# A change to a kernel

A Trainium2 kernel in raw Bass. Each change is traced through the code before it is run; then its result is given, and at the end why.

## The inputs

From the reference program:

~~~python
D_MODEL = 1024
BATCH = 1
SEQ = 256
DEPTH = 1
POOL_WINDOWS = (2, 4, 8, 16)
POOL_WIDTH = D_MODEL // 2
POOL_GROUP = POOL_WIDTH // len(POOL_WINDOWS)
HEAD_DIM = 64
N_HEADS = (D_MODEL // 2) // HEAD_DIM
N_KV_HEADS = 2
ATTN_WIDTH = N_HEADS * HEAD_DIM
KV_WIDTH = N_KV_HEADS * HEAD_DIM
WINDOW = 128
BLOCK = 128
ROPE_THETA = 500000.0
ROT_DIM = HEAD_DIM // 4
MIX_WIDTH = POOL_WIDTH + ATTN_WIDTH
IN_WIDTH = POOL_WIDTH + ATTN_WIDTH + 2 * KV_WIDTH
D_FF = 2816
EPS = 1e-6
NEG_INF = -1e30
CHUNK = 64
Q_BLOCK = 128
N_MEM = 256
SSD_HEADS = 16
SSD_HEAD_DIM = 64
SSD_D_INNER = SSD_HEADS * SSD_HEAD_DIM
SSD_GROUPS = 4
SSD_STATE = 128
SSD_CONV = 4
SSD_XBC = SSD_D_INNER + 2 * SSD_GROUPS * SSD_STATE
MLA_HEADS = 16
MLA_Q_RANK = 384
MLA_KV_RANK = 256
MLA_NOPE = 64
MLA_ROPE = 32
MLA_V = 64
ROPE_THETA_2 = 10000.0
MIX_WIDTH_2 = SSD_D_INNER + MLA_HEADS * MLA_V
IN_SSD = SSD_D_INNER + SSD_XBC + SSD_HEADS
IN_MLA = MLA_Q_RANK + MLA_KV_RANK + MLA_ROPE
MEM_HEADS = 4
def setup_inputs(seed=0):
    out = dict(first_inputs(seed))
    for name, value in second_inputs(seed + 1).items():
        if name != "x":
            out[name + "_2"] = value
    return out
def setup_inputs(seed=0):
    import zlib
    import numpy as np
    out = dict(_drawn_inputs(seed))
    spreads = {}
    factors = {'sinks': 5.391,
     'ffn2_post': 3.181,
     'norm_mix_w_2': 4.384,
     'ssd_conv_b_2': 8.0,
     'ssd_norm_w_2': 6.729,
     'mla_q_norm_w_2': 8.0,
     'mla_kv_norm_w_2': 8.0,
     'norm_memx_w_2': 8.0,
     'norm_mem_w_2': 8.0,
     'norm_ffn_w_2': 6.183,
     'ffn_conv_b_2': 26.319,
     'norm_final_w_2': 22.069,
     'ssd_d_2': 24.293}
    for name, (base, spread) in spreads.items():
        noise = np.random.default_rng([zlib.crc32(name.encode()), seed]).standard_normal(out[name].shape)
        drawn = base * np.exp(spread * noise) if base else spread * noise
        out[name] = __import__('jax').numpy.asarray(drawn.astype(out[name].dtype))
    for name, factor in factors.items():
        out[name] = (out[name] * factor).astype(out[name].dtype)
    return out
~~~

## The kernel

This version passes the check below. Parts that the changes do not touch are left out, as marked.

~~~python
from contextlib import ExitStack
import numpy as np
import concourse.bass as bass
from concourse import mybir
F32 = mybir.dt.float32
F32R = mybir.dt.float32r
BF16 = mybir.dt.bfloat16
I32 = mybir.dt.int32
ACT = mybir.ActivationFunctionType
ALU = mybir.AluOpType
AX = mybir.AxisListType
P = 128
TT = 2
S = TT * P
D = 1024
KT = D // P
DFF = 2816
EPS = 1e-6
# ... lines 19 to 21 left out
HEADS, HD = 8, 64
# ... lines 23 to 26 left out
QK = NOPE + ROPE
# ... lines 28 to 32 left out
MEMH, MEMD = 4, 256
FC = 256
NCH = DFF // FC
RING = 3
UW = 2048
# ... lines 38 to 51 left out
NORMS = [("f0", (1024,)), ("win", (1024,)), ("wa", (512,)), ("wp", (512,)), ("f1", (1024,)), ("in2", (1024,)),
         ("mla", (QR, KVR)), ("out_ssd", (256,) * 4), ("out_mla", None), ("mk", (1024,)),
         ("mq", (1024,)), ("mo", None), ("f2", (1024,))]
NIDX = {n: i for i, (n, _) in enumerate(NORMS)}
BY_TILE = ("f0", "win", "wa", "f1", "in2", "f2")
X_TILES = ("f0", "win", "f1", "in2", "f2")
TILE_ENDS = ("f0", "wout", "f1", "mo", "f2")
SCALE_FIRST = ("wa", "wp", "out_ssd", "mk", "mq")
SLOT0 = {"wp": 4}
GROUPS = [("mla", g, (1, 2), 4, MV) for g in range(4)] + [("mem", g, (2, 2), 2, MEMD) for g in range(2)]
# ... lines 62 to 67 stand in the diff
                         ("mla_q_norm_w_2", 0, 3), ("mla_kv_norm_w_2", 0, 2), ("g_pool", 0, 4),
                         ("g_attn", 0, 4), ("ssd_norm_w_2", 0, 8),
                         ("ssd_conv_w_2", 1, 64), ("ssd_conv_b_2", 1, 16)]:
# ... lines 71 to 80 left out
def col(name):
    if name == "ffn1_pre":
        return COL_F0
    t, r, _ = ROWS[name]
    return COL_AT[t] + r
C_ID, C_TRI, C_GT, C_BAND, C_MASK, C_FREQ = 0, 128, 256, 384, 384 + 4 * 384, 384 + 4 * 384 + 256
NFREQ = ROT1 // 2 + ROT2 // 2
C_N = C_FREQ + NFREQ
def constants():
# ... lines 90 to 104 left out
    f2 = 1.0 / (THETA2 ** (np.arange(0, ROT2, 2) / ROT2))
# ... lines 106 to 112 left out
def two_blocks(nc, a, consts, mla_rows, out):
    with ExitStack() as ctx:
        def sb(name, shape, dt=F32):
            return ctx.enter_context(nc.sbuf_tensor(name, shape, dt))
        def sem(name):
            return ctx.enter_context(nc.semaphore(name))
        raw = [sb(f"raw{i}", [P, UW]) for i in range(RING)]
        w_hi = [sb(f"w_hi{i}", [P, UW], F32R) for i in range(RING)]
        w_lo = [sb(f"w_lo{i}", [P, UW], F32R) for i in range(RING)]
        X = sb("X", [P, TT, D])
        xs = sb("xs", [P, TT, D])
        xT_hi = sb("xT_hi", [P, KT, S], F32R)
        xT_lo = sb("xT_lo", [P, KT, S], F32R)
        hT_hi = sb("hT_hi", [P, 2, S], F32R)
        hT_lo = sb("hT_lo", [P, 2, S], F32R)
        xd_end = sb("xd_end", [P, D])
        junk = xd_end
        gain_row = sb("gain_row", [P, D])
# ... lines 131 to 139 left out
        post_ssq = sb("post_ssq", [P, TT])
        half_ssq = sb("half_ssq", [P, TT, 2])
        post_rstd = sb("post_rstd", [P, TT])
# ... lines 143 to 156 left out
        p_sum = sb("p_sum", [P, 2, TT, 4])
        rec = sb("rec", [P, 2, TT, 4])
        conv_now = sb("conv_now", [P, 8, 2])
# ... lines 160 to 166 stand in the diff
        arena = sb("arena", [P, 18784])
        def view(at, *dims):
            v = arena[:, at:at + int(np.prod(dims))]
# ... lines 170 to 175 left out
        act_in = view(0, TT, 512)
        conv_y = view(1024, 4, S)
        silu_g = view(2048, 2, 256)
        act_s = view(2560, 2, 256)
# ... lines 180 to 211 left out
        PROB = {"mla": (4448, 9568, 1536), "mem": (12288, 14336, 1024)}
        def prob(gi):
            at, _, n = PROB[GROUPS[gi][0]]
            return view(at + gi % 2 * n, n)
        def prob_T(gi):
            _, at, n = PROB[GROUPS[gi][0]]
            return view(at + gi % 2 * n, n)
        ps = ctx.enter_context(nc.psum_tensor("ps", [P, 8, 512], F32))
        dn = ps[:, 4:8, :].rearrange("p (t h) n -> p t (h n)", t=TT)
# ... lines 221 to 225 left out
        ident = cst[:, C_ID:C_ID + P]
# ... lines 227 to 233 left out
        weights_in = [sem(f"weights_in{i}") for i in range(RING)]
        (rounded, resid, unit_used) = map(sem, ("rounded", "resid", "unit_used"))
        x_in = [sem(f"x_in{t}") for t in range(TT)]
        (small_in, pos_in, ident_in, rows_in, gain_in, mem_in, mask_rows_in, out_written) = map(sem, (
            "small_in", "pos_in", "ident_in", "rows_in", "gain_in", "mem_in", "mask_rows_in", "out_written"))
        (cols_ps, cols_ready, consts_bf, half_ready, exp_warm) = map(sem, (
            "cols_ps", "cols_ready", "consts_bf", "half_ready", "exp_warm"))
        (ang_ready, trig_ready) = map(sem, ("ang_ready", "trig_ready"))
        (ssq_done, rstd_done, scaled, xt_ps, xt_hi, xt_lo) = map(sem, (
            "ssq_done", "rstd_done", "scaled", "xt_ps", "xt_hi", "xt_lo"))
        (gu_ps, silu_done, s_ready, hT_ps, hT_hi_done, hT_lo_done) = map(sem, (
            "gu_ps", "silu_done", "s_ready", "hT_ps", "hT_hi_done", "hT_lo_done"))
# ... lines 246 to 251 stand in the diff
            "post_ssq_done", "post_sum_done", "post_rstd_done", "post_t", "x_half", "x_ready"))
        (z1_act, z1_dve, pool_half, dT_ps, dT_ready, pool_ps, pool_ready) = map(sem, (
            "z1_act", "z1_dve", "pool_half", "dT_ps", "dT_ready", "pool_ps", "pool_ready"))
        (rope1_done, qT1_ps, kT1_ps, qT1_ready, kT1_ready) = map(sem, (
            "rope1_done", "qT1_ps", "kT1_ps", "qT1_ready", "kT1_ready"))
        (sc1_ps, neg1_ready, p1_ready, arg1_ready, sexp1_ready, pT1_ps, pT1_act, pT1_dve, o1_ps, o1_ready) = map(sem, (
            "sc1_ps", "neg1_ready", "p1_ready", "arg1_ready", "sexp1_ready", "pT1_ps", "pT1_act", "pT1_dve", "o1_ps",
            "o1_ready"))
        (wa_factor0, wa_scaled0) = map(sem, ("wa_factor0", "wa_scaled0"))
        (sc_ps, negm_ready, p_ready, pT_ps, pT_ready, o_ps, o_ready) = map(sem, (
            "sc_ps", "negm_ready", "p_ready", "pT_ps", "pT_ready", "o_ps", "o_ready"))
        (in2_act, in2_dve, xbT_ps, conv_first, conv_tap, xbc_ready) = map(sem, (
            "in2_act", "in2_dve", "xbT_ps", "conv_first", "conv_tap", "xbc_ready"))
        (dt_arg, dt_exp, adt_ready, dt_ready, cum_ps, cum_exp, cb_ps, cbm_ready) = map(sem, (
            "dt_arg", "dt_exp", "adt_ready", "dt_ready", "cum_ps", "cum_exp", "cb_ps", "cbm_ready"))
        (off_read, side_added, y0_read, zs_ready) = map(sem, ("off_read", "side_added", "y0_read", "zs_ready"))
        (xs_ps, xs_tok_ready, xdt_ready, skip_ready, xd_end_ready, steps_ready, dm_ps, dm_exp, dm_masked, y_ps,
         off_ps, y_ready) = map(sem, ("xs_ps", "xs_tok_ready", "xdt_ready", "skip_ready", "xd_end_ready",
                                      "steps_ready", "dm_ps", "dm_exp", "dm_masked", "y_ps", "off_ps", "y_ready"))
        (q2_act, q2_dve, kv_ps, kv_act, kv_dve, k_rope_done, k_rope_spread, rope2_done, mT_ps, mT_act,
         mT_dve) = map(sem, ("q2_act", "q2_dve", "kv_ps", "kv_act", "kv_dve", "k_rope_done",
                             "k_rope_spread", "rope2_done", "mT_ps", "mT_act", "mT_dve"))
        (m_act, m_dve, m3_ps, m3_act, m3_dve) = map(sem, ("m_act", "m_dve", "m3_ps", "m3_act", "m3_dve"))
        (act_step, dve_step, pool_step) = map(sem, ("act_step", "dve_step", "pool_step"))
# ... lines 276 to 301 left out
        XU = ["f0", "wout", "f1", "out_ssd", "out_mla", "mo", "f2"]
        POST = ["f0", "wout", "f1", "final"]
        POST_SCALE = {"f0": 2.0, "wout": 1.0, "f1": 2.0, "final": 1.0}
# ... lines 305 to 309 left out
        def half_is_done(engine, name, t, h):
            if t and h:
                engine.wait_ge(unit_used, END[name])
            else:
                engine.wait_ge(half_done, 3 * TILE_ENDS.index(name) + 2 * t + h + 1)
# ... lines 315 to 332 left out
        def _(sp):
# ... lines 334 to 401 left out
            two_row_tiles("mk", a["w_mem_k_2"][0])
            two_row_tiles("mv", a["w_mem_v_2"][0])
            two_row_tiles("mq", a["w_mem_q_2"][0])
# ... lines 405 to 413 stand in the diff
            def link(ins):
                steps_n[0] += 1
                ins.then_inc(act_step, 1)
# ... lines 417 to 419 left out
            def split(k, c=0):
                if isinstance(c, int) and k + 3 * c >= UNITS:
                    return
                n = width(k) if isinstance(c, int) else UW
                act.wait_ge(weights_in[k % RING], 32 * c + 32 * (k // RING + 1))
# ... lines 425 to 434 stand in the diff
                    for i, src in enumerate(mem_parts[name]):
                        n, at = parts[i], COL0.get(name, 0) + sum(parts[:i])
                        for t in tiles:
                            if name in X_TILES:
                                if XS_OF[name]:
                                    act.wait_ge(x_ready, 2 * XS_OF[name] - 1 + t)
                                else:
                                    act.wait_ge(x_in[t], 16)
                            elif name in XS_OF:
                                act.wait_ge(x_ready, 2 * XS_OF[name])
                            dst = xs[:, t, at:at + n]
                            if name == "mk":
                                dst = junk[:, :]
                                act.wait_ge(post_ssq_done, 4 * POST.index("f1") + 4)
                                act.wait_ge(ssq_done, parts_done("out_ssd") + t)
                            act.activation(dst, src[:, t, :], ACT.Square, scale=float(n) ** -0.5,
                                           accum_out=sums_of(name)[:, t, PART0.get(name, 0) + i:PART0.get(name, 0) + i + 1])\
                                .then_inc(ssq_done, 1)
            def turned(name, first, n):
                parts = dict(NORMS)[name]
                for k in range(first, first + n):
                    act.wait_ge(xt_ps, kts(name, min(k // 2 * 2 + 2, kt_of(name))))
                    src = ps[:, TURN_BANK[name] + k // 2, k % 2 * S:k % 2 * S + S]
                    if parts:
                        g = col(GAIN[name]) + k
                        act.activation(xT_hi[:, SLOT0.get(name, 0) + k, :], src, ACT.Copy,
                                       scale=cols[:, g:g + 1]).then_inc(xt_hi, 1)
                    else:
                        act.activation(xT_hi[:, k, :], src, ACT.Copy).then_inc(xt_hi, 1)
# ... lines 464 to 471 stand in the diff
                    act.activation(xT_hi[:, k, t * P:t * P + P], turn_at(name, t, k), ACT.Copy,
                                   scale=cols[:, g:g + 1]).then_inc(xt_hi, 1)
            def norm_by_tile(name):
                for t in range(TT):
                    turned_tile(name, t)
# ... lines 477 to 499 stand in the diff
                j = c if peeled is None else 0
                fc = f * NCH + (peeled if peeled is not None else 2)
                split(k + 2, j)
                if peeled != 0 or conv:
                    split(k + 3, j)
                if peeled == NCH - 1:
                    split(k + 4)
                for t in range(TT):
                    if t == 0:
                        act.wait_ge(gu_ps, j + (fc + 1))
                    else:
                        act.wait_ge(unit_used, 3 * j + (k + 2))
                    if conv:
                        act.activation(act_in[:, t, :], ps[:, t, :], ACT.Copy, scale=rstd[:, t, 0:1]).then_inc(u_ready, 1)
                    else:
                        act.activation(silu_g[:, t, :], ps[:, t, 0:FC], ACT.Silu, scale=rstd[:, t, 0:1]).then_inc(silu_done, 1)
                if peeled == 0 and not conv:
                    split(k + 3, j)
                if peeled == NCH - 1:
# ... lines 519 to 525 stand in the diff
                    for q in range(4):
                        act.activation(conv_y[:, q, :], ps[:, 2 + q // 2, q % 2 * S:q % 2 * S + S], ACT.Identity,
                                       bias=conv_now[:, 6 + q // 2, q % 2:q % 2 + 1],
                                       scale=conv_now[:, 4 + q // 2, q % 2:q % 2 + 1]).then_inc(tap2, 1)
# ... lines 530 to 537 stand in the diff
                        act.wait_ge(end_hT_ps, TT * f + t + 1)
                        act.activation(hT_half(hT_hi, t), hT_half(ps[:, 2, :].rearrange("p (q n) -> p q n", q=2), t),
                                       ACT.Copy).then_inc(end_hT_hi, 1)
                else:
                    act.wait_ge(hT_ps, j + (hT_n(fc) + 1))
                    act.activation(hT_hi[:, :, :].rearrange("p a b -> p (a b)"), ps[:, 2, :],
                                   ACT.Copy).then_inc(hT_hi_done, 1)
            def feed_forward(f, conv):
                name = f"f{f}"
                u = U0[name]
                if f == 0:
                    act.wait_ge(cols_ps, 1)
# ... lines 550 to 557 stand in the diff
                    squares(name, (1,))
                else:
                    norm_by_tile(name)
                rstd_is(name)
                chunk(f, conv, u, 0, 0)
                chunk(f, conv, u + 2, 0, 1)
                with act.Fori(0, NCH - 3) as j:
                    chunk(f, conv, u + 5, j, None)
                if f == 0:
                    act.wait_ge(cols_ps, 2)
                    act.activation(cols[:, 0:NCOLS], ps[:, 3, 0:NCOLS], ACT.Copy).then_inc(cols_ready, 1)
# ... lines 569 to 575 left out
            def exps(gi):
                kind, g, nk, hg, dv = GROUPS[gi]
                scale = {"mla": QK ** -0.5, "mem": MEMD ** -0.5}[kind]
# ... lines 579 to 582 left out
                for t in range(TT):
                    act.wait_ge(negm_ready, 2 * gi + t + 1)
                    n = nk[t] * P
                    for h in range(hg):
                        last = act.activation(prob(gi)[:, at:at + n], banks(0, 3)[:, at:at + n], ACT.Exp,
                                              bias=neg_max[:, b, t, h:h + 1], scale=scale,
                                              accum_out=p_sum[:, b, t, h:h + 1])
# ... lines 590 to 610 left out
            def window_exps(w):
# ... lines 612 to 616 left out
                for i, h in enumerate(heads):
                    c = t * HEADS + h
                    last = act.activation(prob1[w % 2][:, i * n:i * n + n], ps[:, w % 2, i * n:i * n + n], ACT.Exp,
                                          bias=neg1[:, c:c + 1], scale=HD ** -0.5, accum_out=sum1[:, c:c + 1])
# ... lines 621 to 633 left out
            def wa_turned(t):
                act.wait_ge(xt_ps, kts("wa", 4 * t + 4))
                for k in range(4):
                    g = col("g_attn") + k
                    act.activation(xT_hi[:, k, t * P:t * P + P], wa_at(t, k), ACT.Copy,
                                   scale=cols[:, g:g + 1]).then_inc(xt_hi, 1)
# ... lines 640 to 685 left out
            for n in range(5):
# ... lines 687 to 690 left out
                if n < 4:
                    if n >= 2:
                        act.wait_ge(xbT_ps, n - 1)
                    act.activation(xbc_in[n % 2][:, 0, :], ps[:, b, :], ACT.Copy,
                                   scale=rstd[:, 0, 0:1]).then_inc(in2_act, 1)
                else:
                    act.activation(tail[:, 0, 0:512], ps[:, b, :], ACT.Copy,
                                   scale=rstd[:, 0, 0:1]).then_inc(in2_act, 1)
                if n >= 1:
# ... lines 700 to 703 left out
                    for q in range(4):
                        ft = 4 * m + q
                        act.activation(conv_x[:, q, :], ps[:, 4 + m % 2 * 2 + q // 2, q % 2 * S:q % 2 * S + S],
                                       ACT.Identity, bias=cols[:, col("ssd_conv_b_2") + ft:col("ssd_conv_b_2") + ft + 1],
                                       scale=cols[:, col("ssd_conv_w_2") + 48 + ft:col("ssd_conv_w_2") + 49 + ft])\
# ... lines 709 to 714 left out
            act.activation(tail[:, 0, 512:TAILW], ps[:, IN2_BANKS[5], 0:TAILW - 512], ACT.Copy,
                           scale=rstd[:, 0, 0:1]).then_inc(in2_act, 1)
# ... lines 717 to 725 left out
            def z_out(n):
                c, b = IN2_CHUNKS[n], IN2_BANKS[n]
                act.wait_ge(unit_used, in2_unit0(n) + 2)
                for t in range(TT):
                    last = act.activation(zg[:, t, 512 * c:512 * c + 512], ps[:, b + t, :], ACT.Copy,
                                          scale=rstd[:, t, 0:1])
# ... lines 732 to 808 left out
        def _(pool):
# ... lines 810 to 921 left out
            def taps(c, n):
                nc.gpsimd.tensor_copy(conv_now[:, :, :], fcols[:, :, bass.ds(n, 2)]).then_inc(taps_ready, 1)
# ... lines 924 to 929 left out
        def _(dve):
# ... lines 931 to 935 left out
            TTn = nc.vector.tensor_tensor
            STT = nc.vector.scalar_tensor_tensor
            def scale_rows(dst, src, factor):
                return nc.vector.tensor_scalar(dst, src, factor, None, ALU.mult)
            def split(k, c=0):
                if isinstance(c, int) and k + 3 * c >= UNITS:
                    return
                n = width(k) if isinstance(c, int) else UW
# ... lines 944 to 956 stand in the diff
                parts = dict(NORMS)[name]
                if name in SCALE_FIRST:
                    rstd_is(name)
                    at = COL0.get(name, 0)
                    for i, src in enumerate(mem_parts[name]):
                        for t in range(TT):
                            c = PART0.get(name, 0) + i
                            last = nc.vector.tensor_scalar(xs[:, t, at:at + parts[i]], src[:, t, :], rstd[:, t, c:c + 1],
# ... lines 965 to 967 left out
            def turned(name, first, n):
                parts = dict(NORMS)[name]
                for k in range(first, first + n):
# ... lines 971 to 973 left out
                    hi = xT_hi[:, slot, :].bitcast(F32)
                    if parts:
                        g = col(GAIN[name]) + k
                        STT(out=xT_lo[:, slot, :], in0=src, scalar=cols[:, g:g + 1], in1=hi, op0=ALU.mult,
                            op1=ALU.subtract).then_inc(xt_lo, 1)
                    else:
                        TTn(xT_lo[:, k, :], src, hi, ALU.subtract).then_inc(xt_lo, 1)
# ... lines 981 to 983 left out
            def turned_tile(name, t, first=0, n=KT):
                for k in range(first, first + n):
                    if k % 2 == 0:
                        dve.wait_ge(xt_hi, kts(name, t * KT + k + 2))
                    g = col(GAIN[name]) + k
                    STT(out=xT_lo[:, k, t * P:t * P + P], in0=turn_at(name, t, k), scalar=cols[:, g:g + 1],
                        in1=xT_hi[:, k, t * P:t * P + P].bitcast(F32), op0=ALU.mult, op1=ALU.subtract).then_inc(xt_lo, 1)
            def times_gain(name, t):
                i = POST.index(name)
                for h in range(2):
                    n = 4 * i + 2 * t + h + 1
                    dve.wait_ge(post_ssq_done, n)
                    if h:
                        STT(out=post_ssq[:, t:t + 1], in0=half_ssq[:, t, 0:1], scalar=EPS * POST_SCALE[name] ** 2,
                            in1=half_ssq[:, t, 1:2], op0=ALU.add, op1=ALU.add).then_inc(post_sum_done, 1)
                    c = slice(512 * h, 512 * h + 512)
                    TTn(xs[:, t, c], ps[:, 4 + 2 * t + h, :], gain_row[:, c], ALU.mult).then_inc(post_t, 1)
            def into_x(name, t):
                i = POST.index(name)
                dve.wait_ge(post_t, 4 * i + 2 * t + 2)
                dve.wait_ge(post_rstd_done, 2 * i + t + 1)
                for h in range(2):
                    c = slice(512 * h, 512 * h + 512)
                    STT(out=X[:, t, c], in0=xs[:, t, c], scalar=post_rstd[:, t:t + 1], in1=X[:, t, c], op0=ALU.mult,
                        op1=ALU.add).then_inc(x_ready if h else x_half, 1)
            def post_and_norm(name, after):
                dve.wait_ge(gain_in, 16 * (POST.index(name) + 1))
                times_gain(name, 0)
                into_x(name, 0)
                turned_tile(after, 0, 0, 4)
                times_gain(name, 1)
                turned_tile(after, 0, 4, 4)
                into_x(name, 1)
                turned_tile(after, 1)
            def add_to_x(name):
# ... lines 1019 to 1029 stand in the diff
                split(k + 2, j)
                if peeled != 0 or conv:
                    split(k + 3, j)
                if peeled == NCH - 1:
                    split(k + 4)
                if not conv:
                    for t in range(TT):
                        dve.wait_ge(silu_done, 2 * j + (2 * fc + t + 1))
                        STT(out=act_s[:, t, :], in0=ps[:, t, FC:2 * FC], scalar=rstd[:, t, 0:1], in1=silu_g[:, t, :],
                            op0=ALU.mult, op1=ALU.mult).then_inc(s_ready, 1)
                if peeled == 0 and not conv:
                    split(k + 3, j)
                if peeled == NCH - 1:
# ... lines 1043 to 1049 stand in the diff
                        for q in range(4):
                            dve.wait_ge(first_done, 4 * j + (4 * n + (q // 2 * 2 + 1 if tap == 1 else q) + 1))
                            src = ps[:, 2 + q // 2, q % 2 * S:q % 2 * S + S]
                            STT(out=conv_y[:, q, back:S], in0=src[:, 0:S - back],
                                scalar=conv_now[:, 2 * tap + q // 2, q % 2:q % 2 + 1], in1=conv_y[:, q, back:S],
                                op0=ALU.mult, op1=ALU.add).then_inc(tap1 if tap == 1 else tap0, 1)
                    dve.wait_ge(conv_silu, j + (n + 1))
                    TTn(act_s[:, :, :], silu_g[:, :, :], conv_y[:, 2:4, :], ALU.mult).then_inc(conv_s, 1)
                    dve.wait_ge(hT_hi_done, j + (hT_n(fc) + 1))
                    TTn(hT_lo[:, :, :], act_s[:, :, :], hT_hi[:, :, :].bitcast(F32), ALU.subtract).then_inc(hT_lo_done, 1)
                elif peeled == NCH - 1:
                    for t in range(TT):
                        dve.wait_ge(end_hT_hi, TT * f + t + 1)
                        TTn(hT_half(hT_lo, t), hT_half(ps[:, 2, :].rearrange("p (q n) -> p q n", q=2), t),
                            hT_half(hT_hi, t).bitcast(F32), ALU.subtract).then_inc(end_hT_lo, 1)
                else:
                    dve.wait_ge(hT_hi_done, j + (hT_n(fc) + 1))
                    TTn(hT_lo[:, :, :].rearrange("p a b -> p (a b)"), ps[:, 2, :],
                        hT_hi[:, :, :].rearrange("p a b -> p (a b)").bitcast(F32), ALU.subtract).then_inc(hT_lo_done, 1)
            n1 = ROT1 // 2
            def angles():
# ... lines 1071 to 1093 left out
                for part in (c1, c2, 2 * np.pi - c1 - c2):
                    link(STT(out=flat(ang[:, :, :, :]), in0=flat(turns[:, :, :, :]), scalar=-float(part),
                             in1=flat(ang[:, :, :, :]), op0=ALU.mult, op1=ALU.add))
                link(nc.vector.tensor_scalar(flat(ang[:, :, :, :])[:, NA:2 * NA], flat(ang[:, :, :, :])[:, NA:2 * NA],
                                             float(np.pi / 2), None, ALU.add))
                nc.vector.tensor_scalar(flat(ang[:, :, :, :]), flat(ang[:, :, :, :]), 3.1415925, -3.1415925,
                                        ALU.min, ALU.max).then_inc(ang_ready, 1)
            def feed_forward(f, conv):
                name = f"f{f}"
# ... lines 1103 to 1110 stand in the diff
                chunk(f, conv, u, 0, 0)
                chunk(f, conv, u + 2, 0, 1)
                with dve.Fori(0, NCH - 3) as j:
                    chunk(f, conv, u + 5, j, None)
# ... lines 1115 to 1121 left out
            def row_max(gi):
                kind, g, nk, hg, dv = GROUPS[gi]
                scale = {"mla": QK ** -0.5, "mem": MEMD ** -0.5}[kind]
# ... lines 1125 to 1422 left out
            nc.vector.tensor_copy(v3[:, 1, :], dn[:, 1, :]).then_inc(m_dve, 1)
# ... lines 1424 to 1428 left out
            dense("mo", 4)
            add_tile("mo", 0)
            add_tile("mo", 1)
# ... lines 1432 to 1448 stand in the diff
                (lh, ll), (rh, rl) = lhs, rhs
                pe.matmul(out_, lh, rh, start=first, stop=False, **kw)
                pe.matmul(out_, lh, rl, start=False, stop=False, **kw)
# ... lines 1452 to 1456 left out
            def norm(name, first=0, n=None):
                if name in SCALE_FIRST and first == 0:
                    pe.wait_ge(scaled, SCALE_FIRST.index(name) + 1)
                src = {"out_mla": o2, "mo": o3, "mla": tail[:, :, T_Q:T_Q + QR + KVR]}.get(name, xs if name in SCALE_FIRST else X)
                for t in range(TT):
                    if name in XS_OF and src is X:
                        if XS_OF[name]:
                            pe.wait_ge(x_ready, 2 * XS_OF[name] - (1 - t if name != "f2" else 0))
# ... lines 1465 to 1475 left out
            def turn_tile(name, t):
                for k in range(KT):
                    if k == 0 and not XS_OF[name]:
                        pe.wait_ge(x_in[t], 16)
                    elif k == 0:
                        pe.wait_ge(x_half, 2 * X_TILES.index(name) - 1 + t)
                    elif k == 4 and XS_OF[name]:
                        pe.wait_ge(x_ready, 2 * XS_OF[name] - 1 + t)
                    if name == "f0" and t == 0 and k == 4:
# ... lines 1485 to 1487 left out
                    pe.transpose(turn_at(name, t, k), X[:, t, k * P:k * P + P], ident).then_inc(xt_ps, 1)
            def first_chunk(name, k, done0=None):
                for t in range(TT):
# ... lines 1491 to 1496 stand in the diff
                            if k == 0 and half == 0 and t == 0 and r < 2:
                                pe.wait_ge(first_resid, 1)
                            elif t == 0:
                                pe.wait_ge(resid, k + half + 1)
                            pe.wait_ge(xt_lo, kts(name, t * KT + 4 * half + r + 1))
                            last = product(ps[:, t, :], xT(4 * half + r, t), wt(k + half, 512 * r, 512),
                                           half == 0 and r == 0, half == 1 and r == 3)
# ... lines 1504 to 1507 left out
            def by_rows(name, i, between=None):
                k = U0[name] + i
                pe.wait_ge(resid, k + 1)
# ... lines 1511 to 1534 left out
            def turned_result(name):
                for i in range(4):
                    k = U0[name] + i
                    pe.wait_ge(resid, k + 1)
                    for ft in range(KT):
                        if i == 0 or ft == 0:
                            xT_there(name, max(2 * i + 1, ft // 2 * 2 + 1))
                        for r in range(2):
                            hi, lo = wt(k, 1024 * r + P * ft, P)
# ... lines 1544 to 1556 left out
            def narrow(k, b, nk, at, n, stride, end=True):
                pe.wait_ge(resid, k + 1)
# ... lines 1559 to 1562 left out
            def gate_up(k, j, between=None):
                for half in range(2):
                    pe.wait_ge(resid, 3 * j + (k + half + 1))
                    for t in range(TT):
                        if between is not None and half == 0 and t == 1:
                            between()
                        for r in range(4):
                            last = product(ps[:, t, :], xT(4 * half + r, t), wt(k + half, 512 * r, 512),
                                           half == 0 and r == 0, half == 1 and r == 3)
                        if half == 1 and t == 0:
                            last.then_inc(gu_ps, 1)
                    last.then_inc(unit_used, 1)
            def down_part(k, r, t, first):
                for h in range(2):
                    last = product(dn[:, t, 512 * h:512 * h + 512],
# ... lines 1578 to 1586 stand in the diff
                pe.wait_ge(resid, 3 * j + (k + 1))
                for r in range(2):
                    for t in range(TT):
                        last = down_part(k, r, t, first)
                last.then_inc(unit_used, 1)
            def down_tile(k, t):
                pe.wait_ge(resid, k + 1)
# ... lines 1594 to 1596 left out
            def end_turn(f, t):
                pe.wait_ge(s_ready, 2 * (f * NCH + NCH - 1) + t + 1)
                if t:
                    pe.wait_ge(end_hT_lo, TT * f + 1)
# ... lines 1601 to 1606 stand in the diff
                        pe.wait_ge(u_ready, 2 * j + (2 * c + t + 1))
                        for q in range(4):
                            last = pe.transpose(ps[:, 2 + q // 2, q % 2 * S + t * P:q % 2 * S + t * P + P],
                                                act_in[:, t, q * P:q * P + P], ident)
                    last.then_inc(uT_ps, 1)
                else:
                    for t in range(TT):
                        pe.wait_ge(s_ready, 2 * j + (2 * (f * NCH + c) + t + 1))
                        for q in range(2):
                            last = pe.transpose(ps[:, 2, q * S + t * P:q * S + t * P + P],
                                                act_s[:, t, q * P:q * P + P], ident)
                    last.then_inc(hT_ps, 1)
# ... lines 1619 to 1623 left out
            def feed_forward(f, conv):
                name = f"f{f}"
                u = U0[name]
                n_hT = hT_n(f * NCH)
# ... lines 1628 to 1631 left out
                else:
                    pe.wait_ge(s_ready, 2 * f * NCH + 1)
# ... lines 1634 to 1636 left out
                with pe.Fori(0, NCH - 3) as j:
                    gate_up(u + 5, j)
                    down(u + 7, j, n_hT + 2, False)
                    turn(f, conv, j, 2)
                if f == 0:
                    small_columns()
                gate_up(u + 3 * NCH - 4, 0)
# ... lines 1644 to 1652 stand in the diff
                    end_turn(f, 0)
                    last = down_tile(k9, 1)
                    last.then_inc(unit_used, 1)
                    end_turn(f, 1)
                for t in range(TT):
                    if not conv:
                        pe.wait_ge(end_hT_lo, TT * f + t + 1)
# ... lines 1660 to 1666 stand in the diff
                if gi and GROUPS[gi - 1][0] == kind:
                    pe.wait_ge(p_ready, 2 * gi)
                at = 0
                for t in range(TT):
                    n = nk[t] * P
                    keys = slice(0, n)
# ... lines 1673 to 2041 left out
~~~

## The check

Each version is built for the chip and then run in the instruction-level simulator with its race detector on. The run must end, and the outputs must be finite and agree with the reference within bounds. A version can fail by a data race, a semaphore race, a deadlock, NaN or inf, wrong values, a read of memory that it has not written, or a refusal by the build. The simulator fills memory that was never written with NaN and refuses most reads of bytes that still belong to an earlier tile. The race detector takes semaphore waits and drains, with what follows from them, as order. Queue order serves between TensorE's matmuls and transposes, except in the row-tile case below; on another engine it does not order a compute instruction's write after an earlier compute instruction's read, whatever the distance. It also counts as data races, when nothing orders them, two engines on one PSUM bank and 32-partition quadrant, reads included; two matmuls from different row tiles of one tiling mode into one bank and quadrant; and two Pool instructions in which different Q7 cores both read or both write the same 16 partitions, the cores being counted from each operand's start partition. A wait on an engine's compute instruction covers its earlier compute instructions. Most reads of SBUF or PSUM bytes last written under another tensor's name are refused, padding included.

## Change 1, to the kernel above

~~~diff
--- before.py
+++ after.py
@@ -62,6 +62,7 @@
 WINDOWS = [(0, (0, 1, 2, 3)), (0, (4, 5, 6, 7)), (1, (0, 1)), (1, (2, 3)), (1, (4, 5)), (1, (6, 7))]
 PT_BY_ACT = (0, 1, 3, 5)
 WOUT_ROWS = (4, 6, 0, 2)
+LAST_BANK = (2, 0, 3, 1)
 ROWS, _at = {}, {0: 0, 1: 0, 2: 0, 3: 0}
 for _name, _tile, _k in [("mix_pre", 0, 8), ("ffn2_pre", 0, 8), ("norm_mix_w_2", 0, 8),
                          ("norm_memx_w_2", 0, 8), ("norm_mem_w_2", 0, 8), ("norm_ffn_w_2", 0, 8),
@@ -160,7 +161,10 @@
         k_rope = sb("k_rope", [P, TT, ROPE])
         sm = sb("sm", [P, 12, TT * SH])
         with ExitStack() as under_arena:
-            under_arena.enter_context(nc.sbuf_tensor("below_spare", [P, 10592], F32))
+            under_arena.enter_context(nc.sbuf_tensor("below_end_hT", [P, 4096], F32))
+            end_hi = under_arena.enter_context(nc.sbuf_tensor("end_hi", [P, 2, S], F32R))
+            end_lo = under_arena.enter_context(nc.sbuf_tensor("end_lo", [P, 2, S], F32R))
+            under_arena.enter_context(nc.sbuf_tensor("below_spare", [P, 10592 - 4096 - 4 * S], F32))
             for i in range(2):
                 w_hi.append(under_arena.enter_context(nc.sbuf_tensor(f"spare_hi{i}", [P, UW], F32R)))
                 w_lo.append(under_arena.enter_context(nc.sbuf_tensor(f"spare_lo{i}", [P, UW], F32R)))
@@ -246,6 +250,10 @@
         (end_hT_ps, end_hT_hi, end_hT_lo, half_done) = map(sem, (
             "end_hT_ps", "end_hT_hi", "end_hT_lo", "half_done"))
         (first_rounded, first_resid) = map(sem, ("first_rounded", "first_resid"))
+        (last_uT, last_tap2, last_tap1, last_tap0, last_silu, last_s, last_hi, last_lo, out_act, out_dve) = map(sem, (
+            "last_uT", "last_tap2", "last_tap1", "last_tap0", "last_silu", "last_s", "last_hi", "last_lo", "out_act",
+            "out_dve"))
+        gain_done = sem("gain_done")
         (u_ready, uT_ps, taps_ready, tap2, tap1, tap0, conv_silu, conv_s) = map(sem, (
             "u_ready", "uT_ps", "taps_ready", "tap2", "tap1", "tap0", "conv_silu", "conv_s"))
         (post_ssq_done, post_sum_done, post_rstd_done, post_t, x_half, x_ready) = map(sem, (
@@ -405,9 +413,11 @@
             two_row_tiles("mo", a["w_mem_o_2"][0])
             feed_forward("f2", a["w_ffn_up_2"][0], a["w_ffn_down_2"][0])
             for t in range(TT):
-                sp.wait_ge(x_ready, 2 * len(XU) + t + 1)
-                sp.dma_start(out[0].rearrange("(t p) n -> p t n", p=P)[:, t, :], xs[:, t, :]).then_inc(out_written, 16)
-            sp.wait_ge(out_written, 16 * TT)
+                for h, done in enumerate((out_act, out_dve)):
+                    c = slice(512 * h, 512 * h + 512)
+                    sp.wait_ge(done, t + 1)
+                    sp.dma_start(out[0].rearrange("(t p) n -> p t n", p=P)[:, t, c], xs[:, t, c]).then_inc(out_written, 16)
+            sp.wait_ge(out_written, 32 * TT)
         @block.scalar
         def _(act):
             steps_n = [0]
@@ -425,10 +435,10 @@
                 if HOME_BEFORE[k] is not None:
                     act.wait_ge(unit_used, 3 * c + (HOME_BEFORE[k] + 1))
                 act.activation(w_hi[HOME[k]][:, 0:n], raw[k % RING][:, 0:n], ACT.Copy).then_inc(rounded, 1)
-            def split_first():
+            def split_first(half):
+                c = slice(UW // 2 * half, UW // 2 * half + UW // 2)
                 act.wait_ge(weights_in[0], 32)
-                act.activation(w_hi[0][:, 0:UW // 2], raw[0][:, 0:UW // 2], ACT.Copy).then_inc(first_rounded, 1)
-                act.activation(w_hi[0][:, UW // 2:UW], raw[0][:, UW // 2:UW], ACT.Copy).then_inc(rounded, 1)
+                act.activation(w_hi[0][:, c], raw[0][:, c], ACT.Copy).then_inc(rounded if half else first_rounded, 1)
             def squares(name, tiles=range(TT)):
                 parts = dict(NORMS)[name]
                 if parts:
@@ -464,8 +474,8 @@
             def norm(name):
                 squares(name)
                 turned(name, 0, kt_of(name))
-            def turned_tile(name, t):
-                for k in range(KT):
+            def turned_tile(name, t, first=0, n=KT):
+                for k in range(first, first + n):
                     if k % 2 == 0:
                         act.wait_ge(xt_ps, kts(name, t * KT + k + 2))
                     g = col(GAIN[name]) + k
@@ -477,23 +487,28 @@
                     squares(name, (t,))
             def post(name):
                 i = POST.index(name)
-                src = X if name == "final" else dn
                 for t in range(TT):
-                    if name == "final":
-                        act.wait_ge(x_ready, 2 * len(XU) - 1 + t)
-                    if name != "final":
-                        for h in range(2):
+                    for h in range(2):
+                        src = ps[:, 4 + 2 * t + h, :]
+                        if name == "final":
+                            src = X[:, t, 512 * h:512 * h + 512]
+                            if h:
+                                act.wait_ge(x_ready, 2 * len(XU) - 1 + t)
+                            else:
+                                act.wait_ge(x_half, 2 * len(TILE_ENDS) - 1 + t)
+                        else:
                             half_is_done(act, name, t, h)
-                            if 4 * i + 2 * t + h:
-                                act.wait_ge(post_ssq_done, 4 * i + 2 * t + h)
-                            act.activation(junk[:, 512 * h:512 * h + 512], ps[:, 4 + 2 * t + h, :], ACT.Square,
-                                           scale=POST_SCALE[name] * float(D) ** -0.5,
-                                           accum_out=half_ssq[:, t, h:h + 1]).then_inc(post_ssq_done, 1)
-                        continue
-                    if 2 * i + t:
-                        act.wait_ge(post_ssq_done, 4 * i + t)
-                    act.activation(junk[:, :], src[:, t, :], ACT.Square, scale=POST_SCALE[name] * float(D) ** -0.5,
-                                   accum_out=half_ssq[:, t, 0:1]).then_inc(post_ssq_done, 1)
+                        if 4 * i + 2 * t + h:
+                            act.wait_ge(post_ssq_done, 4 * i + 2 * t + h)
+                        act.activation(junk[:, 512 * h:512 * h + 512], src, ACT.Square,
+                                       scale=POST_SCALE[name] * float(D) ** -0.5,
+                                       accum_out=half_ssq[:, t, h:h + 1]).then_inc(post_ssq_done, 1)
+                if name == "final":
+                    for t in range(TT):
+                        act.wait_ge(post_rstd_done, 2 * i + t + 1)
+                        act.wait_ge(gain_done, 2 * t + 1)
+                        act.activation(xs[:, t, 0:512], xs[:, t, 0:512], ACT.Copy,
+                                       scale=post_rstd[:, t:t + 1]).then_inc(out_act, 1)
             def rstd_is(name):
                 act.wait_ge(rstd_done, REAL.index(name) + 1)
             def chunk(f, conv, k, c, peeled):
@@ -519,7 +534,21 @@
                     split(k + 5)
                 elif peeled != 0:
                     split(k + 4, j)
-                if conv:
+                if conv and peeled == NCH - 1:
+                    n = fc - 2 * NCH
+                    act.wait_ge(taps_ready, n + 1)
+                    for p in range(2):
+                        act.wait_ge(last_uT, p + 1)
+                        for q in (p, p + 2):
+                            act.activation(conv_y[:, q, :], ps[:, LAST_BANK[q], 0:S], ACT.Identity,
+                                           bias=conv_now[:, 6 + q // 2, q % 2:q % 2 + 1],
+                                           scale=conv_now[:, 4 + q // 2, q % 2:q % 2 + 1]).then_inc(last_tap2, 1)
+                    for p in range(2):
+                        act.wait_ge(last_tap0, 2 * p + 2)
+                        act.activation(silu_g[:, p, :], conv_y[:, p, :], ACT.Silu).then_inc(last_silu, 1)
+                        act.wait_ge(last_s, p + 1)
+                        act.activation(end_hi[:, p, :], act_s[:, p, :], ACT.Copy).then_inc(last_hi, 1)
+                elif conv:
                     n = fc - 2 * NCH
                     act.wait_ge(uT_ps, j + (n + 1))
                     act.wait_ge(taps_ready, j + (n + 1))
@@ -530,8 +559,6 @@
                     act.wait_ge(tap0, 4 * j + (4 * n + 4))
                     act.activation(silu_g[:, :, :], conv_y[:, 0:2, :], ACT.Silu).then_inc(conv_silu, 1)
                     act.wait_ge(conv_s, j + (n + 1))
-                    if peeled == NCH - 1:
-                        act.wait_ge(unit_used, k + 3)
                     act.activation(hT_hi[:, :, :], act_s[:, :, :], ACT.Copy).then_inc(hT_hi_done, 1)
                 elif peeled == NCH - 1:
                     for t in range(TT):
@@ -550,8 +577,10 @@
                     act.activation(cols[:, COL_F0:COL_F0 + KT], ps[:, 3, 0:KT], ACT.Copy).then_inc(cols_ready, 1)
                     act.wait_ge(cols_ready, 1)
                 if f == 0:
-                    turned_tile(name, 0)
-                    split_first()
+                    turned_tile(name, 0, 0, 4)
+                    split_first(0)
+                    turned_tile(name, 0, 4, 4)
+                    split_first(1)
                     squares(name, (0,))
                     split(1)
                     turned_tile(name, 1)
@@ -944,13 +973,11 @@
                 dve.wait_ge(rounded, 3 * c + (k + 1))
                 TTn(w_lo[HOME[k]][:, 0:n], raw[k % RING][:, 0:n], w_hi[HOME[k]][:, 0:n].bitcast(F32),
                     ALU.subtract).then_inc(resid, 1)
-            def split_first():
-                dve.wait_ge(first_rounded, 1)
-                TTn(w_lo[0][:, 0:UW // 2], raw[0][:, 0:UW // 2], w_hi[0][:, 0:UW // 2].bitcast(F32),
-                    ALU.subtract).then_inc(first_resid, 1)
-                dve.wait_ge(rounded, 1)
-                TTn(w_lo[0][:, UW // 2:UW], raw[0][:, UW // 2:UW], w_hi[0][:, UW // 2:UW].bitcast(F32),
-                    ALU.subtract).then_inc(resid, 1)
+            def split_first(half):
+                c = slice(UW // 2 * half, UW // 2 * half + UW // 2)
+                dve.wait_ge(rounded if half else first_rounded, 1)
+                TTn(w_lo[0][:, c], raw[0][:, c], w_hi[0][:, c].bitcast(F32),
+                    ALU.subtract).then_inc(resid if half else first_resid, 1)
             def rstd_is(name):
                 dve.wait_ge(rstd_done, REAL.index(name) + 1)
             def scaled_input(name):
@@ -1019,11 +1046,13 @@
                 dve.wait_ge(unit_used, END[name])
                 for t in range(TT):
                     TTn(X[:, t, :], dn[:, t, :], X[:, t, :], ALU.add).then_inc(x_ready, 1)
+            def add_half(name, t, h):
+                half_is_done(dve, name, t, h)
+                c = slice(512 * h, 512 * h + 512)
+                TTn(X[:, t, c], dn[:, t, c], X[:, t, c], ALU.add).then_inc(x_ready if h else x_half, 1)
             def add_tile(name, t):
                 for h in range(2):
-                    half_is_done(dve, name, t, h)
-                    c = slice(512 * h, 512 * h + 512)
-                    TTn(X[:, t, c], dn[:, t, c], X[:, t, c], ALU.add).then_inc(x_ready if h else x_half, 1)
+                    add_half(name, t, h)
             def chunk(f, conv, k, c, peeled):
                 j = c if peeled is None else 0
                 fc = f * NCH + (peeled if peeled is not None else 2)
@@ -1043,7 +1072,33 @@
                     split(k + 5)
                 elif peeled != 0:
                     split(k + 4, j)
-                if conv:
+                if conv and peeled == NCH - 1:
+                    def last_tap(tap, p):
+                        back = 2 - tap
+                        for i, q in enumerate((p, p + 2)):
+                            if tap == 1:
+                                dve.wait_ge(last_tap2, 2 * p + i + 1)
+                            else:
+                                dve.wait_ge(last_tap1, 2 * p + i + 1)
+                            src = ps[:, LAST_BANK[q], 0:S]
+                            STT(out=conv_y[:, q, back:S], in0=src[:, 0:S - back],
+                                scalar=conv_now[:, 2 * tap + q // 2, q % 2:q % 2 + 1], in1=conv_y[:, q, back:S],
+                                op0=ALU.mult, op1=ALU.add).then_inc(last_tap1 if tap == 1 else last_tap0, 1)
+                    def last_product(p):
+                        dve.wait_ge(last_silu, p + 1)
+                        TTn(act_s[:, p, :], silu_g[:, p, :], conv_y[:, p + 2, :], ALU.mult).then_inc(last_s, 1)
+                    def last_rest(p):
+                        dve.wait_ge(last_hi, p + 1)
+                        TTn(end_lo[:, p, :], act_s[:, p, :], end_hi[:, p, :].bitcast(F32), ALU.subtract).then_inc(last_lo, 1)
+                    last_tap(1, 0)
+                    last_tap(0, 0)
+                    last_tap(1, 1)
+                    last_product(0)
+                    last_tap(0, 1)
+                    last_rest(0)
+                    last_product(1)
+                    last_rest(1)
+                elif conv:
                     n = fc - 2 * NCH
                     for tap, first_done in ((1, tap2), (0, tap1)):
                         back = 2 - tap
@@ -1103,8 +1158,10 @@
                 u = U0[name]
                 if f == 0:
                     dve.wait_ge(cols_ready, 1)
-                    turned_tile(name, 0)
-                    split_first()
+                    turned_tile(name, 0, 0, 4)
+                    split_first(0)
+                    turned_tile(name, 0, 4, 4)
+                    split_first(1)
                     split(1)
                     turned_tile(name, 1)
                 rstd_is(name)
@@ -1432,17 +1489,30 @@
             turned_tile("f2", 0)
             turned_tile("f2", 1)
             feed_forward(2, True)
+            def final_gain(t, h):
+                c = slice(512 * h, 512 * h + 512)
+                dve.wait_ge(x_half if h == 0 else x_ready, (2 * len(TILE_ENDS) if h == 0 else 2 * len(XU)) - 1 + t)
+                TTn(xs[:, t, c], X[:, t, c], gain_row[:, c], ALU.mult).then_inc(gain_done, 1)
+            def final_sum(t):
+                dve.wait_ge(post_ssq_done, 4 * POST.index("final") + 2 * t + 2)
+                STT(out=post_ssq[:, t:t + 1], in0=half_ssq[:, t, 0:1], scalar=EPS * POST_SCALE["final"] ** 2,
+                    in1=half_ssq[:, t, 1:2], op0=ALU.add, op1=ALU.add).then_inc(post_sum_done, 1)
+            def final_scale(t):
+                dve.wait_ge(post_rstd_done, 2 * POST.index("final") + t + 1)
+                dve.wait_ge(gain_done, 2 * t + 2)
+                scale_rows(xs[:, t, 512:1024], xs[:, t, 512:1024], post_rstd[:, t:t + 1]).then_inc(out_dve, 1)
+            dve.wait_ge(gain_in, 64)
             add_tile("f2", 0)
-            add_tile("f2", 1)
-            for t in range(TT):
-                dve.wait_ge(post_ssq_done, 4 * POST.index("final") + t + 1)
-                nc.vector.tensor_scalar(post_ssq[:, t:t + 1], half_ssq[:, t, 0:1], EPS * POST_SCALE["final"] ** 2, None,
-                                        ALU.add).then_inc(post_sum_done, 1)
-            dve.wait_ge(gain_in, 64)
-            for t in range(TT):
-                dve.wait_ge(post_rstd_done, 2 * POST.index("final") + t + 1)
-                STT(out=xs[:, t, :], in0=X[:, t, :], scalar=post_rstd[:, t:t + 1], in1=gain_row[:, :],
-                    op0=ALU.mult, op1=ALU.mult).then_inc(x_ready, 1)
+            final_gain(0, 0)
+            add_half("f2", 1, 0)
+            final_gain(0, 1)
+            final_sum(0)
+            add_half("f2", 1, 1)
+            final_gain(1, 0)
+            final_gain(1, 1)
+            final_sum(1)
+            final_scale(0)
+            final_scale(1)
         @block.tensor
         def _(pe):
             def product(out_, lhs, rhs, first, last, **kw):
@@ -1491,6 +1561,9 @@
                     for half in range(2):
                         if t == 0 and half == 0:
                             turn_tile(name, 0)
+                            if name == "f0":
+                                for _ in range(5):
+                                    pe.matmul(ps[:, 7, 0:P], ident, ident, start=True, stop=True)
                         if t == 0 and half == 1:
                             turn_tile(name, 1)
                         for r in range(4):
@@ -1578,9 +1651,9 @@
                                    (hT_hi[:, r, t * P:t * P + P], hT_lo[:, r, t * P:t * P + P]),
                                    wt(k, 1024 * r + 512 * h, 512), first and r == 0, False)
                 return last
-            def down_half(k, r, t, h):
+            def down_half(k, r, t, h, hi, lo):
                 return product(dn[:, t, 512 * h:512 * h + 512],
-                               (hT_hi[:, r, t * P:t * P + P], hT_lo[:, r, t * P:t * P + P]),
+                               (hi[:, r, t * P:t * P + P], lo[:, r, t * P:t * P + P]),
                                wt(k, 1024 * r + 512 * h, 512), False, r == 1)
             def down(k, j, n_hT, first):
                 pe.wait_ge(hT_lo_done, j + n_hT)
@@ -1601,6 +1674,14 @@
                 for q in range(2):
                     last = pe.transpose(ps[:, 2, q * S + t * P:q * S + t * P + P], act_s[:, t, q * P:q * P + P], ident)
                 last.then_inc(end_hT_ps, 1)
+            def last_turn():
+                pe.wait_ge(u_ready, 2 * NCH)
+                for p in range(2):
+                    for t in range(TT):
+                        for q in (p, p + 2):
+                            last = pe.transpose(ps[:, LAST_BANK[q], t * P:t * P + P],
+                                                act_in[:, t, q * P:q * P + P], ident)
+                    last.then_inc(last_uT, 1)
             def turn(f, conv, j, c):
                 if conv:
                     for t in range(TT):
@@ -1644,9 +1725,9 @@
                 k9, k10 = u + 3 * NCH - 2, u + 3 * NCH - 1
                 if conv:
                     pe.wait_ge(hT_lo_done, n_hT + NCH - 1)
-                    turn(f, conv, 0, NCH - 1)
+                    last_turn()
                     down(k9, 0, n_hT + NCH - 1, False)
-                    pe.wait_ge(hT_lo_done, n_hT + NCH)
+                    pe.wait_ge(last_lo, 2)
                 else:
                     pe.wait_ge(hT_lo_done, n_hT + NCH - 1)
                     down_tile(k9, 0)
@@ -1660,7 +1741,7 @@
                     pe.wait_ge(resid, k10 + 1)
                     for h in range(2):
                         for r in range(2):
-                            last = down_half(k10, r, t, h)
+                            last = down_half(k10, r, t, h, *((end_hi, end_lo) if conv else (hT_hi, hT_lo)))
                         last.then_inc(unit_used if t and h else half_done, 1)
             def scores(gi):
                 kind, g, nk, hg, dv = GROUPS[gi]
~~~

### Trace

1. Hunks in order.
- `LAST_BANK = (2, 0, 3, 1)`: one PSUM bank per q.
- Allocation: `end_hi`, `end_lo` (F32R, [P,2,S]) under the arena, in a scope that closes before `arena` is allocated.
- New semaphores `last_*`, `out_act`, `out_dve`, `gain_done`.
- SP: four half-row output DMAs, final wait 64.
- ACT: `split_first(half)`, ranged `turned_tile`, `post("final")` by halves plus a scale of `xs[:, t, 0:512]`, a new last conv chunk, the `unit_used, k + 3` wait removed, f0 reordered.
- DVE: the same splits, `add_half`, a new last conv chunk, a new final sequence.
- PE: five dummy matmuls into bank 7, `down_half(hi, lo)`, `last_turn`, wait on `last_lo`.

2. Space and alias. 4096 + 512 + 512 + (10592 − 4096 − 1024 = 5472) = 10592 words, so the spares stay in place. `end_hi` is arena words 4096..4607, `end_lo` 4608..5119. The f2 views end below: `act_in` 0..1023, `conv_y` 1024..2047, `silu_g` 2048..2559, `act_s` 2560..3071. `prob` for "mla" at 4448 overlaps, but belongs to an earlier phase that PE has passed before `last_uT`, on which the first `end_hi` write depends. Are the new names written before being read? ACT writes `end_hi[:, p, :]` for p = 0, 1, DVE writes `end_lo[:, p, :]` after `last_hi >= p+1`, PE reads after `last_lo >= 2`. All bytes are written under their own names first.

3. f0 reorder. PE at t=0, half 0: `turn_tile(0)`, then r=0 needs `first_resid` 1 and `xt_lo` 1; r=2 needs `resid` 1 and `xt_lo` 3. ACT: turns 0..3, `first_rounded`, turns 4..7, `rounded`. DVE: turns 0..3, `first_resid`, turns 4..7 (needs `xt_hi` up to 8), `resid`. ACT's turns need `xt_ps` up to 8, all issued in `turn_tile(0)` before PE's waits. No cycle forms. The bank layout of `turn_at` and the wait at `k == 4` are left out.

4. Dummy matmuls into `ps[:, 7, 0:P]`, fp32 `ident` both sides: SBUF operands, PSUM output, 128 columns. The later `down(..., first)` opens bank 7 with `start=first` behind them on the TensorE queue. Whether `turn_at("f0", 0, k)` lies in bank 7 is left out.

5. `last_turn`. It writes banks 2, 3 (p=0), then 0, 1 (p=1). Banks 0, 1 were read by ACT's `act_in` copies: chunk 10 makes `u_ready` 21 and 22, and `pe.wait_ge(u_ready, 2 * NCH)` = 22 covers both. Banks 2, 3 were read by chunk 9's taps; `pe.wait_ge(hT_lo_done, n_hT + NCH - 1)` = n_hT+10 is chunk 9's DVE increment, which follows its taps and, through `hT_hi_done`, ACT's. Closed on both pairs.

6. Bank sharing in the last chunk. ACT p=0 reads bank 2 (`last_tap2` 1) and bank 3 (2) while PE writes 0, 1. `last_tap(1, 0)` reads bank 2 after 1, bank 3 after 2. ACT p=1 reads bank 0 (3), bank 1 (4); `last_tap(1, 1)` waits 3 and 4. DVE enters each bank only after ACT's single read of it; `down(k9)` writes banks 4..7. No two engines meet.

7. SBUF in the last chunk. `last_tap(0, p)` waits `last_tap1 >= 2p+i+1`, its own earlier write. `last_tap0` counts 1, 2 (p=0), 3, 4 (p=1); ACT waits `2p+2`. `last_product(p)` reads `conv_y[:, p+2]`, covered through `last_silu`. `act_s[:, p]` is rewritten after chunk 9's DVE read: `hT_lo_done` → PE → `last_uT` → ACT → `last_silu` orders it; the same chain orders the `conv_y` and `silu_g` rewrites. Deadlock test: ACT silu 0 needs `last_tap0` 2, given before `last_product(0)`; ACT waits `last_s` 1; DVE's `last_tap(1, 1)` needs `last_tap2` 4, issued earlier on ACT; `last_tap(0, 1)`, then `last_rest(0)` needs `last_hi` 1; silu 1 needs 4. It runs through.

8. Removed waits. `unit_used, k + 3` guarded `hT_hi` against `down(k9)`; the write now goes to `end_hi`. `hT_lo_done` n_hT+11 is no longer reached and its PE wait is replaced. The removed `x_ready` increments 15, 16 fed only the replaced SP waits among printed lines.

9. Final counts. `x_ready`: 7 names in `XU`, f2 gives 13, 14; `2 * len(XU) - 1 + t` = 13+t. `x_half`: five `TILE_ENDS`, f2 gives 9, 10; `2 * 5 - 1 + t` = 9+t, consistent with `turn_tile("f2")` waiting 2·4−1+t = 7+t for "mo". `post_ssq_done`: i=3, waits 12..15, increments to 13..16; `final_sum` waits 14 and 16. `gain_done`: (0,0)=1, (0,1)=2, (1,0)=3, (1,1)=4; ACT waits 2t+1, `final_scale` 2t+2, each its own half. `post_rstd_done` 7, 8 comes from lines left out.

10. `final_gain` writes `xs`. Earlier `xs` writers are ACT's `squares("f2")`, before ACT's chunks, ordered via `last_hi`. ACT's square reads X after `x_half`/`x_ready`. `junk` was written in f2-era order through `post_ssq_done` 12; `half_ssq[:, t, 1]` was last read by f1's `times_gain`, covered by `x_ready` 13. DVE cycle test: `final_sum(0)` needs ACT squares (0,0), (0,1), which need 9 and 13, both issued earlier; `final_sum(1)` needs 10 and 14, also earlier; ACT's scale at t=0 comes after all four squares and needs `gain_done` 1 and rstd 7. None waits backward.

11. `add_half("f2", t, h)` reads bank 4+2t+h after `half_done` 13, 14, 15 or `END`; PE then writes only later banks. Values: mean squares of both halves at scale D^-0.5 sum with EPS; X·gain·rstd is the same product, reordered. Tap indices match the general branch, with q in bank columns 0..255 holding both tiles.

12. SP. DMA (t, 0) waits `out_act >= t+1`, (t, 1) waits `out_dve >= t+1`; disjoint output ranges. Four DMAs share `out_written`; the one wait is for the total, 64, which needs every increment. Each new semaphore has a single incrementing engine.

13. Weighing. No fault follows from the printed lines. The riskiest new access is `last_turn` writing banks 0 and 1, closed by `pe.wait_ge(u_ready, 2 * NCH)`; next is bank 7 under the dummy matmuls, which cannot be tested against unprinted `turn_at`, and eleven more semaphores. The forecast is a pass.

Verdict before the run: it passes the check (chance of passing: 77 in 100).

### Result

The version passed the check. It also gave the right result on a Trainium2 chip.

## Why change 1 passed

A near version failed with a data race:

~~~text
PsumBankConflict: PSUM bank conflict (core 0): DVE READ(ps) and the earlier Activation READ(ps) both use PSUM bank 2, partitions 0-31, and nothing orders them: the earlier instruction is Activation instruction #624 and engine DVE is only synchronized with Activation instructions through #623.
Prior Instruction I-1445 : ACT Activation out=[dt.float32@arena_set+1536:[[18784, 128], [1, 256]]] in=[dt.float32@ps_set+1280:[[4096, 128], [1, 256]], dt.float32@conv_now_set+14:[[16, 128], [1, 1]], dt.float32@conv_now_set+10:[[16, 128], [1, 1]], 0] func=ActivationFunctionType.Identity  update:S[last_tap2]++1
[cut]
~~~

From that version to this one:

~~~diff
--- before.py
+++ after.py
@@ -63,4 +63,5 @@
 PT_BY_ACT = (0, 1, 3, 5)
 WOUT_ROWS = (4, 6, 0, 2)
+LAST_BANK = (2, 0, 3, 1)
 ROWS, _at = {}, {0: 0, 1: 0, 2: 0, 3: 0}
 for _name, _tile, _k in [("mix_pre", 0, 8), ("ffn2_pre", 0, 8), ("norm_mix_w_2", 0, 8),
@@ -540,5 +541,5 @@
                         act.wait_ge(last_uT, p + 1)
                         for q in (p, p + 2):
-                            act.activation(conv_y[:, q, :], ps[:, 2 + q % 2, q // 2 * S:q // 2 * S + S], ACT.Identity,
+                            act.activation(conv_y[:, q, :], ps[:, LAST_BANK[q], 0:S], ACT.Identity,
                                            bias=conv_now[:, 6 + q // 2, q % 2:q % 2 + 1],
                                            scale=conv_now[:, 4 + q // 2, q % 2:q % 2 + 1]).then_inc(last_tap2, 1)
@@ -1080,5 +1081,5 @@
                             else:
                                 dve.wait_ge(last_tap1, 2 * p + i + 1)
-                            src = ps[:, 2 + q % 2, q // 2 * S:q // 2 * S + S]
+                            src = ps[:, LAST_BANK[q], 0:S]
                             STT(out=conv_y[:, q, back:S], in0=src[:, 0:S - back],
                                 scalar=conv_now[:, 2 * tap + q // 2, q % 2:q % 2 + 1], in1=conv_y[:, q, back:S],
@@ -1679,5 +1680,5 @@
                     for t in range(TT):
                         for q in (p, p + 2):
-                            last = pe.transpose(ps[:, 2 + q % 2, q // 2 * S + t * P:q // 2 * S + t * P + P],
+                            last = pe.transpose(ps[:, LAST_BANK[q], t * P:t * P + P],
                                                 act_in[:, t, q * P:q * P + P], ident)
                     last.then_inc(last_uT, 1)
~~~

The most fragile place is the new last conv chunk, where ScalarE and VectorE both read PSUM and `last_tap(1, p)` waits only `last_tap2 >= 2 * p + i + 1`, one ACT read at a time. The deciding rule is in the Trainium skill, "PSUM — Partial Sum Buffer": two engines on one bank and quadrant collide, two reads and disjoint columns included. The message applies the same rule.

In the near version `ps[:, 2 + q % 2, q // 2 * S:...]` puts q = 0 and q = 2 in bank 2. ACT's read for q = 2 is I-1445: `ps_set+1280` is bank 2 (1024) plus column 256, and `arena_set+1536` is `conv_y[:, 2]`. It raises `last_tap2` to 2. The message is cut before the DVE read, but the code fixes it: only the first one, q = 0 in `last_tap(1, 0)`, waits for 1 alone, matching "through #623"; every later DVE read of bank 2 follows the wait for 2.

`LAST_BANK = (2, 0, 3, 1)` gives each q its own bank, so a wait on one ACT read clears that bank. The general branch also shares banks, and is protected there by `q // 2 * 2 + 1 if tap == 1`, which waits for both ACT reads of a bank. Reusing banks 0 and 1 is closed by `pe.wait_ge(u_ready, 2 * NCH)`. The near version on a chip: not run.

The trace in hindsight. Step 6 decided it: one bank per q, DVE waits 1, 2, 3, 4 matching ACT's single read of banks 2, 3, 0, 1. Step 13 ranked `last_turn`'s writes as riskiest; the near version shows the bank map checked in step 6 was the sharper place.

Step 13 is right in "eleven more semaphores": ten plus `gain_done`. Step 10 is false on `junk`: `post_ssq_done` 12 is the last square of `post("f1")`, and `squares("mk")` writes `junk` after waiting for that count, so 12 does not cover the last earlier write; that order has to come from other waits, and the pass shows that it holds.

Steps 3, 4 and 9 rested on left-out lines (`turn_at`, `post_rstd_done`), step 8 on printed waits alone. The pass, with the right result on a chip, settles bank 7, the semaphore count and those waits for this run.

To carry over. When a change lets VectorE start on a PSUM slice as soon as ScalarE has read that slice, map every slice to its bank and check that the wait covers all of ScalarE's reads of that bank and quadrant, since disjoint columns do not separate two readers.
